# A change to a kernel

A Trainium2 kernel in raw Bass. Each change is traced through the code before it is run; then its result is given, and at the end why.

## The inputs

From the reference program:

~~~python
D_MODEL = 1024
BATCH = 1
SEQ = 256
DEPTH = 2
N_A_LAYERS = DEPTH // 2
N_B_LAYERS = DEPTH - N_A_LAYERS
D_FF = 2816
CONV_WIDTH = 3
N_HEADS = 16
N_KV_GROUPS = 4
HEADS_PER_GROUP = N_HEADS // N_KV_GROUPS
HEAD_DIM = D_MODEL // N_HEADS
N_BRANCH = 3
CMP_BLOCK = 32
CMP_STRIDE = 16
CMP_HIDDEN = 2 * HEAD_DIM
SLC_BLOCK = 64
N_SELECT = 16
WINDOW = 512
Q_BLOCK = 128
N_BUCKETS = 32
MAX_EXACT = N_BUCKETS // 2
MAX_DISTANCE = 4096
EPS = 1e-6
NEG = -1e30
BIG = 1e30
QBLK = 128
NORM_EPS = 1e-6
ROPE_BASE = 10000.0
MAX_POS_OFFSET = 4096
A_HEADS = 8
A_HEAD_DIM = 64
IDX_HEADS = 4
IDX_DIM = 64
DSA_TOPK = 256
A_WIDTH = A_HEADS * A_HEAD_DIM
B_HEADS = 4
B_QK_DIM = 64
B_V_DIM = 128
RET_CHUNK = 128
B_WIDTH = B_HEADS * B_V_DIM
C_HEADS = 4
C_QK_DIM = 64
C_V_DIM = 128
C_WIDTH = C_HEADS * C_V_DIM
D_HEADS = 8
D_NOPE_DIM = 64
D_ROPE_DIM = 32
D_V_DIM = 64
D_Q_LORA = 256
D_KV_LORA = 128
D_WIDTH = D_HEADS * D_V_DIM
EVEN_MIX_WIDTH = A_WIDTH + B_WIDTH
EVEN_IN = sum(EVEN_WIDTHS)
def setup_inputs(seed=0):
    out = dict(first_inputs(seed))
    for name, value in second_inputs(seed + 1).items():
        if name != "x":
            out[name + "_2"] = value
    return out
def setup_inputs(seed=0):
    import zlib
    import numpy as np
    out = dict(_drawn_inputs(seed))
    spreads = {}
    factors = {'ffn2_norm': 3.116,
     'attn_q_norm': 7.746,
     'kv_norm': 5.181,
     'k_norm': 7.448,
     'cmp_pe_k': 4.583,
     'post_norm_2': 3.446,
     'diff_subln_2': 6.727,
     'mla_q_norm_2': 8.0,
     'mla_kv_norm_2': 8.0}
    for name, (base, spread) in spreads.items():
        noise = np.random.default_rng([zlib.crc32(name.encode()), seed]).standard_normal(out[name].shape)
        drawn = base * np.exp(spread * noise) if base else spread * noise
        out[name] = __import__('jax').numpy.asarray(drawn.astype(out[name].dtype))
    for name, factor in factors.items():
        out[name] = (out[name] * factor).astype(out[name].dtype)
    return out
~~~

## The kernel

This version passes the check below. Parts that the changes do not touch are left out, as marked.

~~~python
from contextlib import ExitStack
import numpy as np
import concourse.bass as bass
from concourse import mybir
F32 = mybir.dt.float32
F32R = mybir.dt.float32r
BF16 = mybir.dt.bfloat16
I32 = mybir.dt.int32
ALU = mybir.AluOpType
ACT = mybir.ActivationFunctionType
AX = mybir.AxisListType.X
P = 128
T = 256
D = 1024
KT = D // P
# ... lines 16 to 26 left out
SQRT_D = 0.125
# ... lines 28 to 31 left out
C_ID, C_ONE, C_BLK, C_PB, C_PD, C_M, C_DEC, C_FRB, C_FRD, C_PM = (
# ... lines 33 to 36 left out
G_FFN1_0, G_FFN1_1, G_MIX_0, G_MIX_1, G_FFN2_0, G_FFN2_1, G_PRE_0, G_PRE_1, G_POST_0, G_POST_1, G_KV = range(11)
def shape_constants():
# ... lines 39 to 43 left out
    for m in range(P):
        lo = m % 64 < 32
        c[m + 32 if lo else m - 32, C_PB + m] = -1.0 if lo else 1.0
    for m in range(64, 96):
        lo = m < 80
# ... lines 49 to 80 left out
def build(nc, a, out):
    ctx = ExitStack()
    with ctx:
# ... lines 84 to 86 left out
        def S(name):
            if name not in sems:
                sems[name] = ctx.enter_context(nc.semaphore(name))
            return sems[name]
        raw_a = sb("raw_a", [P, 2, KT, T])
        raw_b = sb("raw_b", [P, 2, D])
        wah, wal = sb("wah", [P, 2, KT, T], F32R), sb("wal", [P, 2, KT, T], F32R)
        wbh, wbl = sb("wbh", [P, 2, D], F32R), sb("wbl", [P, 2, D], F32R)
        hres = sb("hres", [P, KT, T])
        sqs = sb("sqs", [P, 512])
        cst = sb("cst", [P, C_W])
        arena = sb("arena", [P, 44, T])
# ... lines 99 to 104 left out
        gains = par[:, 0:88].rearrange("p (g t) -> p g t", t=KT)
# ... lines 106 to 116 left out
        eps = sb("eps", [P, 1])
        lut = sb("lut", [P, 1])
        rt = sb("rt", [P, 512])
        rstd = sb("rstd", [P, 512])
        tmp = sb("tmp", [P, 2, 512])
        gate_hid = sb("gate_hid", [P, 4, T])
# ... lines 123 to 125 left out
        HN_AT = [T * t for t in range(KT - 1)] + [T * KT + 112, T * (KT - 1)]
        hnh, hnl = Tiles(hn_tiles, HN_AT), Tiles(hn_tiles, [2432 + at for at in HN_AT])
        rms = sb("rms", [P, T + 2])
        rtok, rln = rms[:, 0:2], rms[:, 2:T + 2]
# ... lines 130 to 133 left out
        rs = sb("rs", [P, 2 * ND, 2])
        gates = sb("gates", [P, 2, 48])
        widx = sb("widx", [P, 2, 4])
        iwT = tmp[64:68, 1, 0:T]
        gateT = tmp[0:48, 1, 0:T]
        hcmp = sb("hcmp", [P, 2, 60])
        hcmpT = arena[0:60, 0].rearrange("p (v c) -> p v c", v=2)
# ... lines 141 to 146 stand in the diff
            s = g % ND
            return pbuf[:, 2 * s:2 * s + 2, :] if s < 3 else tmp[:, :, 0:384]
        def two_banks(i, rows, w):
            return psum[0:rows, 512 * i:512 * (i + 2)].rearrange("p (b c) -> p b c", b=2)[:, :, 0:w]
        fscr = nc.dram_tensor("bias_rows", (P, 16, BW), F32, kind="Internal").ap()
        def acc(o):
            return bank[o // 2][:, (o % 2) * T:(o % 2 + 1) * T]
        ident = cst[:, C_ID:C_ID + P]
        blk1 = cst[:, C_BLK:C_BLK + P]
        one1 = cst[:, C_ONE:C_ONE + P]
        causal = cst[:, C_M:C_M + 384]
        xn = arena[:, 0:8, :].rearrange("p (a b) c -> p a (b c)", a=2)
        raw = arena[:, 0:4]
        raws = arena[:, 4:8]
        kT = arena[:, 8:12]
        kS = arena[:, 12:16]
        vn = arena[:, 16:20].rearrange("p (r t) c -> p r t c", r=2)
        qT = arena[:, 20:28]
# ... lines 165 to 170 stand in the diff
        iq, ik = arena[:, 16:18], arena[:, 18]
        bqk = arena[:, 19:23]
        bv = arena[:, 23:27].rearrange("p (t a) c -> p t (a c)", t=2)
        bg = arena[:, 27:31]
        score = arena[:, 31:33]
        relus = arena[:, 33:35], arena[:, 41:43]
        rot = arena[:, 35:39]
        dmask = arena[:, 39:41].rearrange("p a c -> p (a c)")[:, 0:384]
        cq, ck = arena[:, 0:4], arena[:, 4:8]
# ... lines 180 to 201 left out
        class Ring:
# ... lines 203 to 207 left out
            def wait_free(self, eng, i=0, u=0):
                eng.wait_ge(self.free, self.n + u + 1 + 2 * i)
# ... lines 210 to 216 left out
            def advance(self, chunks=1, parts=1):
                for c in range(chunks):
                    self.base[self.slot(c)] += 16 * parts
                self.n += chunks
# ... lines 221 to 274 left out
        for half in range(2):
# ... lines 276 to 279 left out
        for i, w in enumerate(("cmp_pe_k", "cmp_pe_v")):
            PARAMS.append((vecs[16 * i:16 * i + 16, 1, :], a[w].rearrange("(j b) d -> j (b d)", b=2)))
        PARAMS.append((w2v[:, :], a["cmp_w2_v"]))
        NPAR, NGAIN = len(PARAMS), 1
        OUT_ORDER = {"nsa": list(range(8)), "even": list(range(8)), "odd": [4, 5, 6, 7, 0, 1, 2, 3]}
        A0 = len(Q_COLS) % 2
        def row_tile(th, ta, i):
            if 2 <= i < 6:
# ... lines 288 to 294 stand in the diff
        def _(sp):
            wa, wb = Ring("a"), Ring("b")
            def load_in(f, i, u):
                wa.wait_free(sp, i, u)
                s = wa.slot(u)
                for g in range(2):
                    sp.dma_start(raw_a[:, s, :, g * P:(g + 1) * P], ffn_in[f][:, :, g, bass.ds(i * T + u * P, P)]
# ... lines 302 to 305 left out
            def load_ffn(f, extra={}):
                def load_out(i, u):
                    sp.wait_ge(S("b_lo"), wb.n + u + 1 + 2 * i)
                    s = wb.slot(u)
                    sp.dma_start(raw_b[:, s], ffn_out[f][:, bass.ds(i * 2 + u, 1), :].rearrange("p a c -> p (a c)")
                                 ).then_inc(wb.loaded[s], 16)
# ... lines 312 to 323 left out
            def load_conv():
                def load(i, u):
                    load_groups(i, u, 0, (0, 1))
                    sp.wait_ge(S("b_lo"), wb.n + u + 1 + 2 * i)
                    s = wb.slot(u)
                    sp.dma_start(raw_b[:, s], conv_out[:, bass.ds(i * 2 + u, 1), :].rearrange("p a c -> p (a c)")
                                 ).then_inc(wb.loaded[s], 16)
                    load_groups(i, u, 1, (2,))
                def load_groups(i, u, j, groups):
                    wa.wait_free(sp, 2 * i, 2 * u + j)
# ... lines 334 to 343 left out
            def load_a(dst, src):
                wa.wait_free(sp)
                s = wa.slot()
                sp.dma_start(dst(s), src).then_inc(wa.loaded[s], 16)
                wa.advance()
            def load_rows(w, order, between=lambda: None):
                v = kmaj(w)
                def load(c, sem):
                    sp.dma_start(row_tile(raw_b, raw_a, c), v[:, order[c], :]).then_inc(sem, 16)
                for c in range(2):
                    sp.wait_ge(S("b_lo"), wb.n + c + 1)
                    load(c, wb.loaded[c % 2])
                for c in range(2, 6):
                    sp.wait_ge(S("a_free"), wa.n + 1 + (c - 2) // 2)
                    load(c, S(f"row_loaded{c}"))
                between()
                for c in range(6, KT):
                    sp.wait_ge(S("b_lo"), wb.n + c - 3)
                    load(c, wb.loaded[c % 2])
            def rows_split(u):
                sp.wait_ge(S("b_lo"), wb.n + 2 * u + 6)
            for tt in range(2):
                sp.dma_start(xn[:, tt, :], a["x"][0, tt * P:(tt + 1) * P, :]).then_inc(S("x_loaded"), 16)
# ... lines 367 to 380 left out
            sp.wait_ge(S("bias_stored"), 128)
# ... lines 382 to 386 left out
            def later_diagonals():
                for u in range(2, 8):
                    sp.wait_ge(S("max_ready"), 3 * (u - 1))
# ... lines 390 to 394 left out
            wb.advance_rows()
            load_ffn(3)
            load_cols(even_w, EVEN_COLS)
            sp.wait_ge(S("rot_ready"), 1)
            sp.dma_start(uq, kmaj(a["mla_w_uq_2"][0])).then_inc(S("latent_w_loaded"), 16)
            sp.dma_start(ukv, a["mla_w_ukv_2"][0]).then_inc(S("latent_w_loaded"), 16)
            load_rows(a["w_out_even_2"][0], OUT_ORDER["even"])
            for u in range(2):
                rows_split(u)
# ... lines 404 to 417 stand in the diff
        def whole(b):
            return b[:, :].rearrange("p (t c) -> p t c", t=2)
        def fm(chunk, dst, silu_=False):
            return dict(chunk=chunk, kind="F", parts=[("F", 0, lambda w: w[:, 0:P], P), ("F", T, lambda w: w[:, P:T], P)],
                        moves=[(dst, whole, slice(0, P))],
                        silu=dst.rearrange("p t c -> p (t c)") if silu_ else None)
        def nat(chunk, col, n, dst, func=ACT.Copy):
            return dict(chunk=chunk, kind="N", parts=[("N", T * tt, lambda w: w[:, col:col + n], tt) for tt in range(2)],
                        moves=[(dst[:, tt], T * tt, n) for tt in range(2)], func=func, silu=None)
# ... lines 427 to 468 left out
        def nsa_duos():
            duos = []
            for pair in range(8):
# ... lines 472 to 476 left out
                duos.append(dict(kind="cmp", q=q, k=[kcT[r, g * NC:(g + 1) * NC] for r in rows],
                                 bias=tcmp[:, :].rearrange("p (i n h) -> p h i n", i=2, h=16)[:, 2 * pair:2 * pair + 2],
                                 scale=SQRT_D, v=[vc[:, g * 64:(g + 1) * 64]] * 2, rows=rows, coef=gate[0],
                                 first=True, last=False, **tile))
                for br in range(2):
                    src = [kT if (g % 2) == half else kS for half in range(2)]
                    duos.append(dict(kind="full", q=q, k=[src[i][rows[i], 2 * br + g // 2] for i in range(2)],
                                     bias=t384[:, pair % 2, :, :], scale=SQRT_D,
# ... lines 485 to 487 left out
        def even_duos():
            duos = []
            rows = [slice(0, 64), slice(64, P)]
            for pair in range(4):
                duos.append(dict(kind="full", q=[eq[r, pair] for r in rows], k=[ek[r, pair] for r in rows],
                                 bias=dmask[:, None, :].to_broadcast([P, 2, 384]), scale=SQRT_D,
# ... lines 494 to 496 left out
        def odd_duos():
            duos = []
            bias = causal[:, None, :].to_broadcast([P, 2, 384])
            rows = [slice(0, 64), slice(64, P)]
            for h in range(4):
                v = [cv[:, t, h * P:(h + 1) * P] for t in range(2)]
                duos.append(dict(kind="full", q=[cq[r, h] for r in rows], k=[ck[r, h] for r in rows], bias=bias,
                                 scale=SQRT_D, v=[v, v], rows=[slice(0, P)] * 2, coef="lambda", first=True, last=True,
                                 tile=h, unit=h, gate=None))
            for pair in range(4):
                hs = (2 * pair, 2 * pair + 1)
                duos.append(dict(kind="full", q=[q96[0:96, h] for h in hs], k=[k96[0:96, h] for h in hs], bias=bias,
                                 scale=96 ** -0.5, v=[[mv[:, t, h * 64:(h + 1) * 64] for t in range(2)] for h in hs],
# ... lines 510 to 522 left out
        TILE_COUNT = {"nsa": {c: c + 1 for c in range(8)}, "even": {0: 9, 1: 10, 2: 11, 3: 12, 4: 13, 5: 13, 6: 14, 7: 14},
                      "odd": {4: 15, 5: 16, 6: 17, 7: 18, 0: 19, 1: 19, 2: 20, 3: 20}}
        @block.tensor
        def _(pe):
            wb = Ring("b")
            n = dict(half=0, rn=0, sq=0, sqn=0, pj=0, ffn=0, hid=0, sa=0, tok=0, copy=0, res=RES, fold=0)
            mm = nc.tensor.matmul
            pe.sem_inc(wb.free, 2)
            def sum_squares(nacc, w, mat, src=None, dst=None):
                src = sqs[:, :] if src is None else src
                dst = bank[6] if dst is None else dst
                n["sq"] += 1
                pe.wait_ge(S("sq_ready"), n["sq"])
                if dst is bank[6]:
                    pe.wait_ge(S("rt_ready"), n["rn"])
                for t in range(nacc):
                    m = mm(dst[:, 0:w], mat, src[:, t * w:(t + 1) * w], start=t == 0, stop=t == nacc - 1)
# ... lines 540 to 554 stand in the diff
                    n["fold"] += 1
                    pe.wait_ge(S("fold_ready"), n["fold"])
                    m = mm(bank[7][:, T:2 * T], one1, sqm[:, 2 * j, :], start=j == 0, stop=j == 3)
                m.then_inc(S("ss_ready"), 1)
                n["rn"] += 1
                n["sqn"] += 4
            def turn_rms():
# ... lines 562 to 567 left out
            def first_chunk(dsts, cols):
                for k in range(KT):
                    pe.wait_ge(S("gh_ready"), n["hn"] + k + 1)
                    for i, (dst, c) in enumerate(zip(dsts, cols)):
                        wh, wl = c(k)
# ... lines 573 to 584 left out
            def add_rows(i, u, xh, xl, chunks, tiles=None, first=False):
                last = isinstance(i, int) and 2 * i + u == chunks - 1
                pe.wait_ge(S("b_lo"), wb.n + u + 3 + 2 * i)
                s = wb.slot(u)
                th, tl = tiles or (wbh[:, s], wbl[:, s])
                for o in range(KT):
                    c = slice(o * P, (o + 1) * P)
                    m = mm3(acc(o), th[:, c], tl[:, c], xh, xl, first and o % 2 == 0, last and o % 2 == 1)
                    if last and o % 2:
                        m.then_inc(S("acc_ready"), 1)
                    elif o == KT - 1:
                        m.then_inc(wb.free, 1)
# ... lines 597 to 605 left out
            def ffn(sums=True, extra=lambda: None, halves=False):
                def up(i, u):
                    if not (halves and i is FIRST and u == 0):
                        pe.wait_ge(S("a_lo"), n["sa"] + u + 1 + 2 * i)
# ... lines 610 to 643 left out
            def conv():
# ... lines 645 to 671 left out
                def after_first():
                    pe.wait_ge(S("res_ready"), n["res"])
# ... lines 674 to 678 left out
            def project(name, between=lambda chunk: None):
                jobs = JOBS[name]
                for idx, job in enumerate(jobs):
                    chunk = job["chunk"]
                    pe.wait_ge(S("a_lo"), n["sa"] + chunk + 1)
# ... lines 684 to 688 left out
                    if n["pj"] >= 2:
                        (wait_finished if ALL_JOBS[n["pj"] - 2]["kind"] == "N" else wait_scaled)(pe, n["pj"] - 1)
                    if idx == 0:
# ... lines 692 to 697 left out
                        pe.wait_ge(S("res_ready"), n["res"])
# ... lines 699 to 715 left out
                n["sa"] += len(COLS[name])
            def mix_out(name):
                pe.wait_ge(S("rt_ready"), n["rn"])
                for i, c in enumerate(OUT_ORDER[name]):
                    if c in TILE_COUNT[name]:
                        pe.wait_ge(S("tile_ready"), TILE_COUNT[name][c])
                    add_rows(i // 2, i % 2, hnh[:, c, :], hnl[:, c, :], KT,
# ... lines 723 to 728 stand in the diff
                for st in range(M + LAG + 1):
                    between(st)
                    if st < M:
                        g, du = d0 + st, duos[st]
                        x0 = 2 * (g % 2)
                        q, k = du["q"], du["k"]
# ... lines 735 to 766 left out
                    if st >= LAG + 1:
# ... lines 768 to 770 left out
                        o, v_, first, last = bank[4 + gu % 2], du["v"], du["first"], du["last"]
# ... lines 772 to 877 left out
            def retention_scores(heads):
                for h in heads:
# ... lines 880 to 885 left out
                    mm(b[:, T:384], k[:, P:T], q[:, P:T], start=True, stop=True).then_inc(S("ret_s"), 1)
# ... lines 887 to 896 left out
            def even_between(c):
# ... lines 898 to 903 left out
                elif c == 4:
                    wait_scaled(pe, PJ["q"] + 4)
                    pe.wait_ge(S("rt_ready"), n["rn"])
# ... lines 907 to 916 left out
                elif c == 7:
                    wait_finished(pe, PJ["q"] + 6)
                    pe.wait_ge(S("rt_ready"), n["rn"])
# ... lines 920 to 923 left out
                elif c == 10:
                    pe.wait_ge(S("ret_out"), 4)
                    for j in range(2):
                        x = mm(bank[2 + j][:, :], one1, bqk[:, 2 * j:2 * j + 2, :], start=True, stop=True)
                    x.then_inc(S("gn_sum"), 1)
                elif c in (12, 13):
                    sum_squares(1, 512, one1)
            project("even", even_between)
            wait_scaled(pe, PJ["even"])
# ... lines 933 to 940 stand in the diff
                elif c == 3:
                    sum_squares(1, T, one1)
                elif c == 4:
                    wait_scaled(pe, PJ["even"] + 3)
                    mm(bank[7][64:96, 0:T], cst[64:96, C_PD + 64:C_PD + 96], dkr[64:96, :], start=True, stop=True
                       ).then_inc(S("dkr_swap"), 1)
# ... lines 947 to 955 left out
                elif c == 6:
                    pe.wait_ge(S("rt_ready"), n["rn"])
# ... lines 958 to 970 left out
                elif c == 8:
                    for j in range(4):
                        pe.wait_ge(S("k96_evac"), j + 1)
                        mm(bank[j][0:96, :], cst[0:96, C_PD:C_PD + 96], q96[0:96, 2 * j:2 * j + 2, :],
                           start=True, stop=True).then_inc(S("q96_swap"), 1)
            project("odd", odd_between)
            pe.wait_ge(S("odd_in"), 1)
            def sum_heads(st):
                if st in (9, 10):
# ... lines 980 to 1003 stand in the diff
            n = dict(rn=0, pj=0, ffn=0, acc=0, mix=0)
            wa, wb = Ring("a"), Ring("b")
            n["sa"] = 0
            act.dma_start(cst[:, 0:C_BLK], a["consts"][:, 0:C_BLK]).then_inc(S("const_loaded"), 16)
            for dst, src in PARAMS[:NGAIN]:
                act.dma_start(dst, src).then_inc(S("gains_loaded"), 16)
            def hi_a(parts=1, w=T, i=0, u=0):
                wa.wait_loaded(act, i, u, parts)
                s = (n["sa"] + u) % 2
                act.activation(wah[:, s, :, 0:w], raw_a[:, wa.slot(u), :, 0:w], ACT.Copy).then_inc(S("a_hi"), 1)
            def hi_b(i=0, u=0):
                wb.wait_loaded(act, i, u)
                act.wait_ge(wb.free, wb.n + u + 1 + 2 * i)
                s = wb.slot(u)
                act.activation(wbh[:, s], raw_b[:, s], ACT.Copy).then_inc(S("b_hi"), 1)
            def hi_row(c):
                if c < 2:
                    act.wait_ge(wb.loaded[c], wb.base[c] + 16)
                    act.wait_ge(wb.free, wb.n + c + 1)
                elif c < 6:
                    act.wait_ge(S(f"row_loaded{c}"), 16 * (n["mix"] + 1))
                else:
                    act.wait_ge(wb.loaded[c % 2], wb.base[c % 2] + 32)
                    act.wait_ge(wb.free, wb.n + c - 3)
                act.activation(row_tile(wbh, wah, c), row_tile(raw_b, raw_a, c), ACT.Copy).then_inc(S("b_hi"), 1)
# ... lines 1029 to 1043 left out
            def squares(srcs, dst=None):
                dst = sqs[:, :] if dst is None else dst
                at = 0
                act.wait_ge(S("ss_ready"), n["rn"])
# ... lines 1048 to 1051 left out
            def take_root(w, inv, dst=None, used=0, src=None):
                dst = rt if dst is None else dst
                src = bank[6] if src is None else src
                act.wait_ge(S("ss_ready"), n["rn"] + 1)
                act.wait_ge(S("rt_used"), n["rn"] - used)
                act.activation(dst[:, 0:w], src[:, 0:w], ACT.Sqrt, bias=eps[:, 0:1], scale=inv
                               ).then_inc(S("rt_ready"), 1)
                n["rn"] += 1
# ... lines 1060 to 1077 stand in the diff
            def last_tile_again(g):
                t = KT - 1
                act.activation(hnh[:, KT, :], hres[:, t, :], ACT.Copy, scale=gains[:, g, t:t + 1]
                               ).then_inc(S("copy_hi"), 1)
            def wait_residual(t):
                act.wait_ge(S("res_ready"), RES * n["res"] + (t + 1 if t < 2 else t // 2 + 2))
            def square_residual(j):
                act.activation(sqm[:, 2 * j:2 * j + 2, :].rearrange("p t c -> p (t c)"),
                               hres[:, 2 * j:2 * j + 2, :].rearrange("p t c -> p (t c)"), ACT.Square
                               ).then_inc(S("sqn_ready"), 1)
            def deferred_norm(g):
                act.wait_ge(S("ss_ready"), n["rn"])
# ... lines 1090 to 1098 left out
            def root_pairs():
                act.wait_ge(S("ss_ready"), n["rn"] + 1)
                act.wait_ge(S("rt_used"), n["rn"])
                act.activation(rt[:, 0:T], bank[7][:, T:2 * T], ACT.Sqrt, bias=eps[:, 0:1], scale=1.0 / D
                               ).then_inc(S("rt_ready"), 1)
                n["rn"] += 1
            def ffn(g, after, sums=True, tasks={}, first=lambda: None, root_first=False):
                hi_b()
                def step(i, u, more_a=True, more_b=True, last=None):
                    gs = (n["ffn"] + u) % 2
                    act.wait_ge(S("gs_ready"), n["ffn"] + u + 3 + 2 * i)
                    act.activation(silu[:, gs, :], tmp[:, gs, 0:T], ACT.Silu).then_inc(S("silu_ready"), 1)
# ... lines 1111 to 1209 left out
            def attend(name, behind=lambda st: None):
                duos = STAGES[name]
                M, d0 = len(duos), DBASE[name]
                for st in range(M + LAG + 2):
# ... lines 1214 to 1231 left out
                    if st < M:
# ... lines 1233 to 1237 left out
                        else:
                            for m in range(2):
                                r, p = 2 * (g % ND) + m, probs(g)[:, m]
                                for lo, hi, i in ((0, T, 1), (T, 384, 0)):
                                    x = act.activation(p[:, lo:hi], p[:, lo:hi], ACT.Exp, scale=-1.0,
                                                       bias=nmx[:, r, i:i + 1], accum_out=sm[:, r, i:i + 1])
# ... lines 1244 to 1300 left out
            def copy_compressed():
                act.wait_ge(S("cmp_turned"), 1)
                for v in range(2):
                    act.activation(hcmp[:, v, :], bank[7 - v][:, T:T + 60], ACT.Copy).then_inc(S("hcmp_ready"), 1)
# ... lines 1305 to 1327 left out
            def even_between(c):
# ... lines 1329 to 1332 left out
                if c in (4, 6):
                    for h in (c - 4, c - 3):
# ... lines 1335 to 1337 left out
                        act.activation(relus[h % 2], bank[h % 2][:, :].rearrange("p (t c) -> p t c", t=2), ACT.Relu,
                                       scale=1.0 / 16).then_inc(S("relu_ready"), 1)
                elif c in (7, 9):
                    for h in ((0, 1) if c == 7 else (2, 3)):
                        act.wait_ge(S("ret_o"), h + 1)
                        act.activation(bqk[:, h, :], bank[6 + h % 2][:, 0:T], ACT.Copy).then_inc(S("ret_out"), 1)
                if c in (12, 13):
                    take_root(512, 1.0 / P, (rt, sqs)[c - 12], c - 12)
                if c in (11, 12):
                    j = c - 11
                    act.wait_ge(S("gn_centered"), j + 1)
                    squares([(bqk[:, 2 * j:2 * j + 2, :].rearrange("p t c -> p (t c)"), 512)])
            project("even", even_between)
            wait_scaled(act, n["pj"])
            mix_first()
# ... lines 1353 to 1359 stand in the diff
                    wait_scaled(act, PJ["even"] + 2)
                    squares([(dq[:, 0:2, :].rearrange("p t c -> p (t c)"), 512)])
                elif c == 2:
                    take_root(T, 1.0 / 256)
                    squares([(dq[:, 2, :], T)])
                elif c == 3:
# ... lines 1366 to 1369 left out
                elif c == 5:
                    for j in range(4):
                        act.wait_ge(S("q96_mm"), j + 1)
                        act.activation(q96[0:96, 2 * j:2 * j + 2, :].rearrange("p t c -> p (t c)"),
                                       bank[j][0:96, :], ACT.Copy).then_inc(S("q96_evac"), 1)
                elif c == 6:
                    act.wait_ge(S("mv_mm"), 1)
                    for tt in range(2):
                        act.activation(mv[:, tt, :], bank[6 + tt][:, :], ACT.Copy).then_inc(S("mv_evac"), 1)
                elif c == 7:
                    for j in range(4):
                        act.wait_ge(S("k96_mm"), j + 1)
                        act.activation(k96[0:64, 2 * j:2 * j + 2, :].rearrange("p t c -> p (t c)"),
                                       bank[j][0:64, :], ACT.Copy).then_inc(S("k96_evac"), 1)
            project("odd", odd_between)
            mix_first()
            def c_norm(st):
                if st in (7, 9):
                    j = (st - 7) // 2
                    act.wait_ge(S("c_out"), j + 1)
                    squares([(cq[:, 2 * j:2 * j + 2, :].rearrange("p t c -> p (t c)"), 512)], (sqs[:, :], rstd[:, :])[j])
                elif st in (10, 11):
# ... lines 1392 to 1407 stand in the diff
            v.sem_inc(S("conv_ready"), 2)
            def inverse_root(w):
                v.wait_ge(S("rt_ready"), n["rn"] + 1)
                link(v.reciprocal(rstd[:, 0:w], rt[:, 0:w]))
                v.sem_inc(S("rt_used"), 1)
                n["rn"] += 1
            def inverse_rms(tokens=False):
                v.wait_ge(S("rt_ready"), n["rn"] + 1)
                link(v.reciprocal(rln, rt[:, 0:T]))
                v.sem_inc(S("rt_used"), 1)
                if tokens:
                    v.sem_inc(S("rms_ready"), 1)
                n["rn"] += 1
            def lo_a(w=T, i=0, u=0):
                v.wait_ge(S("a_hi"), n["sa"] + u + 1 + 2 * i)
                s = (n["sa"] + u) % 2
                v.tensor_tensor(wal[:, s, :, 0:w], raw_a[:, (n["ra"] + u) % 2, :, 0:w],
                                wah[:, s, :, 0:w].bitcast(F32), ALU.subtract).then_inc(S("a_lo"), 1)
                v.wait_ge(S("a_lo"), n["sa"] + u + 1 + 2 * i)
                v.sem_inc(S("a_free"), 1)
# ... lines 1428 to 1432 left out
            def gained_lo(g, tiles=range(KT)):
                for t in tiles:
                    n["gh"] += 1
                    v.wait_ge(S("gh_ready"), n["gh"])
                    v.scalar_tensor_tensor(hnl[:, t, :], hres[:, t, :], gains[:, g, t:t + 1],
                                           hnh[:, t, :].bitcast(F32), ALU.mult, ALU.subtract
                                           ).then_inc(S("hn_ready"), 1)
# ... lines 1440 to 1442 left out
            def project(name, between=lambda chunk: None):
                jobs = JOBS[name]
                for c in range(len(COLS[name])):
# ... lines 1446 to 1448 left out
                    for job in jobs:
# ... lines 1450 to 1452 left out
                        if job["kind"] == "F":
                            v.wait_ge(S("pj_ready"), n["pj"])
# ... lines 1455 to 1469 left out
            def residual(scale, g=None):
                for lo, hi in RESIDUALS:
                    if lo != 1:
                        n["acc"] += 1
                        v.wait_ge(S("acc_ready"), n["acc"])
                    h = hres[:, lo:hi, :].rearrange("p t c -> p (t c)")
                    o = bank[lo // 2][:, lo % 2 * T:lo % 2 * T + (hi - lo) * T]
                    v.scalar_tensor_tensor(h, o, scale, h, ALU.mult, ALU.add).then_inc(S("res_ready"), 1)
                v.sem_inc(wb_free, 1)
# ... lines 1479 to 1511 stand in the diff
                n["copy"] += 1
                def step(i, u, more=True):
                    hs, gs = (n["hid"] + u) % 2, (n["ffn"] + u) % 2
                    v.wait_ge(S("gu_ready"), n["ffn"] + u + 1 + 2 * i)
                    v.tensor_tensor(tmp[:, gs, :].rearrange("p (g c) -> p g c", g=2),
                                    bank[4 + gs][:, :].rearrange("p (g c) -> p g c", g=2),
                                    rln[:, None, :].to_broadcast([P, 2, T]), ALU.mult).then_inc(S("gs_ready"), 1)
# ... lines 1519 to 1525 left out
                for c in range(head):
                    step(c // 2, c % 2)
                    if c == 0:
                        v.wait_ge(S("copy_hi"), n["copy"])
# ... lines 1530 to 1549 left out
            def conv(after):
                r2 = rstd[:, 0:T]
                link(v.memset(tmp[:, 0, 0:2], 0.0))
                def first_lows(half):
                    k, s = slice(4 * half, 4 * half + 4), n["sa"] % 2
                    v.wait_ge(*((S("half_hi"), 1) if half == 0 else (S("a_hi"), n["sa"] + 1)))
                    x = v.tensor_tensor(wal[:, s, k, :], raw_a[:, n["ra"] % 2, k, :], wah[:, s, k, :].bitcast(F32),
                                        ALU.subtract)
                    if half:
                        x.then_inc(S("a_lo"), 1)
                        v.wait_ge(S("a_lo"), n["sa"] + 1)
                        v.sem_inc(S("a_free"), 1)
# ... lines 1562 to 1590 left out
                    v.tensor_tensor(wal[:, s, :, 0:w], raw_a[:, (n["ra"] + j) % 2, :, 0:w],
                                    wah[:, s, :, 0:w].bitcast(F32), ALU.subtract).then_inc(S("a_lo"), 1)
# ... lines 1593 to 1611 left out
            def attend(name, between=lambda st: None, behind=lambda st: None):
# ... lines 1613 to 1615 left out
                for st in range(M + back):
# ... lines 1617 to 1637 left out
                            link(v.scalar_tensor_tensor(p, s_, du["scale"], du["bias"], ALU.mult, ALU.add))
# ... lines 1639 to 1675 left out
                    if st >= back and duos[st - back]["last"]:
# ... lines 1677 to 1680 left out
                        src = bank[4 + (u0_ + du["unit"]) % 2][:, 0:T]
# ... lines 1682 to 1693 left out
                            v.sem_inc(S("tile_ready"), 1)
                        elif name != "odd" or tile >= 4:
                            v.wait_ge(S("o_evac"), u0_ + du["unit"] + 1)
                            split(hnh[:, tile, :], hnl[:, tile, :], dst).then_inc(S("tile_ready"), 1)
# ... lines 1698 to 1800 left out
                        v.sem_inc(S("rt_used"), 1)
# ... lines 1802 to 1839 left out
                v.sem_inc(S("rt_used"), 1)
# ... lines 1841 to 1846 left out
            SPANS = {1: (0, T), 0: (T, P)}
            def best(tt, rounds):
                lo, w = SPANS[tt]
# ... lines 1850 to 1903 left out
                x.then_inc(S("tile_ready"), 1)
# ... lines 1905 to 1909 left out
            def rotate_queries(j):
                v.wait_ge(S("q96_swap"), j + 1)
                q2 = q96[r, 2 * j:2 * j + 2, :]
                turned = tmp[r, 0, :].rearrange("p (t c) -> p t c", t=2)
# ... lines 1914 to 1917 left out
            def odd_between(c):
                if c == 0:
# ... lines 1920 to 1923 left out
                    v.sem_inc(S("lam_in"), 1)
# ... lines 1925 to 1934 left out
                elif c == 4:
                    v.wait_ge(S("dkr_swap"), 1)
                    link(v.tensor_tensor(tmp[r, 0, 0:T], bank[7][r, 0:T], rope[r, 3, :], ALU.mult))
                    v.sem_inc(S("dkr_turned"), 1)
# ... lines 1939 to 1952 left out
            wait_scaled(v, PJ["odd"])
            wait_finished(v, PJ["even"] + 9)
            v.wait_ge(S("mv_evac"), 2)
            v.sem_inc(S("odd_in"), 1)
            def c_norm(j):
                v.wait_ge(S("rt_ready"), n["rn"] + (1, 2)[j == 0])
                link(v.reciprocal(rstd[:, 0:512], (rt, sqs)[j][:, 0:512]))
                v.sem_inc(S("rt_used"), 1)
# ... lines 1961 to 1963 left out
                link(v.scalar_tensor_tensor(c2, c2, gsub[:, 0:1], rstd[:, :], ALU.mult, ALU.mult))
                link(v.scalar_tensor_tensor(c2, c2, 1.0 - LAM_INIT, g2, ALU.mult, ALU.mult))
                for t in (2 * j, 2 * j + 1):
                    x = split(hnh[:, t, :], hnl[:, t, :], cq[:, t, :])
                x.then_inc(S("tile_ready"), 1)
            attend("odd")
# ... lines 1970 to 1978 stand in the diff
            n = dict(b=0, sa=0, sqn=0)
            def fold_squares():
                for j in range(4):
                    g.wait_ge(S("sqn_ready"), n["sqn"] + j + 1)
                    g.tensor_tensor(sqm[:, 2 * j, :], sqm[:, 2 * j, :], sqm[:, 2 * j + 1, :], ALU.add
                                    ).then_inc(S("fold_ready"), 1)
                n["sqn"] += 4
            def after_first_a(name):
                g.wait_ge(S("a_lo"), n["sa"] + 2)
# ... lines 1988 to 1993 left out
            def lo_b(i=0, u=0):
                g.wait_ge(S("b_hi"), n["b"] + u + 1 + 2 * i)
                s = (n["b"] + u) % 2
                low_quarters(wbl[:, s], raw_b[:, s], wbh[:, s]).then_inc(S("b_lo"), 1)
# ... lines 1998 to 2003 left out
            for dst, src in PARAMS[NGAIN:6]:
                g.dma_start(dst, src).then_inc(S("norms_loaded"), 16)
            g.wait_ge(S("rb_one"), 1)
            g.dma_start(lamp[:, :, :], a["diff_lambda_2"].to_broadcast([P, 4, 64])).then_inc(S("lamp_loaded"), 16)
            fold_squares()
            after_first_a("ffn")
            for c in range(FC):
# ... lines 2011 to 2013 left out
                if c % 2 and c < 16:
                    q = slice(8 * (c - 1), 8 * (c + 1))
                    g.dma_start(fscr[q].rearrange("q h m -> h q m"),
                                frow[0:16, None, 0:BW].to_broadcast([16, 16, BW])).then_inc(S("bias_stored"), 16)
# ... lines 2018 to 2031 left out
            for w in range(2):
                for gr in range(4):
                    for b in range(2):
                        src = raw if gr % 2 == b else raws
# ... lines 2036 to 2053 left out
            def mix(name):
                attend(name)
                for c in range(POOL_LOWS[name]):
                    g.wait_ge(S("b_hi"), n["b"] + c + 1)
                    low_quarters(row_tile(wbl, wal, c), row_tile(raw_b, raw_a, c), row_tile(wbh, wah, c)
                                 ).then_inc(S("b_lo"), 1)
# ... lines 2060 to 2063 left out
            g.wait_ge(S("kT_ready"), 1)
            for d in range(2):
                g.dma_start(kS[64 * d:64 * d + 64], kT[64 - 64 * d:128 - 64 * d]).then_inc(S("swap_kT"), 16)
            n["sa"] += len(Q_COLS)
            mix("nsa")
            fold_squares()
            after_first_a("ffn")
# ... lines 2071 to 2077 stand in the diff
         "conv_w_in", "conv_w", "conv_w_out", "attn_w_q", "attn_q_norm", "attn_w_o", "kv_norm", "w_kv", "k_norm",
         "cmp_pe_k", "cmp_pe_v", "cmp_w1_k", "cmp_w2_k", "cmp_w1_v", "cmp_w2_v", "rel_bias", "positions_2",
         "pre_norm_2", "post_norm_2", "w_in_even_2", "w_out_even_2", "w_in_odd_2", "diff_lambda_2",
         "diff_subln_2", "mla_q_norm_2", "mla_kv_norm_2", "mla_w_uq_2", "mla_w_ukv_2", "w_out_odd_2"]
def kernel(**inputs):
    import concourse.bacc as bacc
# ... lines 2084 to 2095 left out
~~~

## The check

Each version is built for the chip and then run in the instruction-level simulator with its race detector on. The run must end, and the outputs must be finite and agree with the reference within bounds. A version can fail by a data race, a semaphore race, a deadlock, NaN or inf, wrong values, a read of memory that it has not written, or a refusal by the build. The simulator fills memory that was never written with NaN and refuses most reads of bytes that still belong to an earlier tile.

## Change 1, to the kernel above

~~~diff
--- before.py
+++ after.py
@@ -141,6 +141,7 @@
         kcT = lamj[:, 0:60]
         vc = sb("vc", [NC, T])
         top8 = sb("top8", [P, 8])
+        part_sums, token_sums, token_roots = top8[:, 0:4], top8[:, 4:6], top8[:, 6:8]
         psum = ctx.enter_context(nc.psum_tensor("psum", [P, 8 * 512], F32))
         bank = [psum[:, 512 * i:512 * (i + 1)] for i in range(8)]
         def probs(g):
@@ -165,6 +166,9 @@
         blk = arena[:, 28:36].rearrange("p a c -> p (a c)")[:, 0:1920].rearrange("p (v j c) -> p v j c", v=2, j=16)
         frow = t384[:, :, :, :].rearrange("p a b c -> p (a b c)")
         sqm = arena[:, 36:44]
+        turned_in = sqm.rearrange("p (j t) c -> p j (t c)", t=2)
+        gain_row = gate_hid[:, :, :].rearrange("p a c -> p (a c)")
+        with_gain = arena[:, 8:16].rearrange("p (j t) c -> p j (t c)", t=2)
         eq, ek = arena[:, 0:4], arena[:, 4:8]
         ev = arena[:, 8:12].rearrange("p (t a) c -> p t (a c)", t=2)
         eg = arena[:, 12:16]
@@ -288,7 +292,9 @@
                 return ta[:, (A0 + (i - 2) // 2) % 2, 4 * (i % 2):4 * (i % 2) + 4, :].rearrange("p k t -> p (k t)")
             return th[:, i % 2]
         RES = 5
-        Y_BANK = (4, 5, 7, 6)
+        TURN_BANK = (6, 7, 0, 1)
+        def turned(t):
+            return bank[TURN_BANK[t // 2]][:, t % 2 * T:(t % 2 + 1) * T]
         POOL_LOWS = {"nsa": 2, "even": 7, "odd": 6}
         block = ctx.enter_context(nc.Block())
         @block.sync
@@ -404,14 +410,13 @@
                 load_cols(odd_w, ODD_COLS[u:u + 1])
             wb.advance_rows()
             load_cols(odd_w, ODD_COLS[2:])
-            load_rows(a["w_out_odd_2"][0], OUT_ORDER["odd"])
+            def load_gain_row():
+                sp.wait_ge(S("k96_evac"), 4)
+                sp.dma_start(gain_row, a["post_norm_2"][1:2, :].to_broadcast([P, D])).then_inc(S("gain_row_loaded"), 16)
+            load_rows(a["w_out_odd_2"][0], OUT_ORDER["odd"], load_gain_row)
             for j in range(4):
-                half, tt = j // 2, j % 2
-                c = slice(half * 512, (half + 1) * 512)
-                if j == 2:
-                    sp.wait_ge(S("y_third"), 1)
-                else:
-                    sp.wait_ge(S("y_copied"), min(j + 1, 3))
+                tt, c = j // 2, slice(j % 2 * 512, (j % 2 + 1) * 512)
+                sp.wait_ge(S("y_done"), j + 1)
                 sp.dma_start(out[0, tt * P:(tt + 1) * P, c], xn[:, tt, c]).then_inc(S("y_stored"), 16)
             sp.wait_ge(S("y_stored"), 64)
             sp.wait_ge(S("bias_stored"), 128)
@@ -540,15 +545,6 @@
                 m.then_inc(S("ss_ready"), 1)
                 n["rn"] += 1
             n["hn"] = 0
-            def sum_residual():
-                pe.wait_ge(S("rt_ready"), n["rn"])
-                for j in range(4):
-                    n["half"] += 1
-                    pe.wait_ge(S("half_ready"), n["half"])
-                    m = mm(bank[6][:, 0:T], one1, sqm[:, 2 * j, :], start=j == 0, stop=j == 3)
-                m.then_inc(S("ss_ready"), 1)
-                n["rn"] += 1
-                n["sqn"] += 4
             def sum_pairs():
                 pe.wait_ge(S("rt_ready"), n["rn"])
                 for j in range(4):
@@ -723,6 +719,27 @@
                              (row_tile(wbh, wah, i), row_tile(wbl, wal, i)), i == 0)
                 n["res"] += RES
                 wb.advance(KT)
+            def mix_out_tokens(name):
+                pe.wait_ge(S("rt_ready"), n["rn"])
+                for i, c in enumerate(OUT_ORDER[name]):
+                    if c in TILE_COUNT[name]:
+                        pe.wait_ge(S("tile_ready"), TILE_COUNT[name][c])
+                    pe.wait_ge(S("b_lo"), wb.n + i + 3)
+                    th, tl = row_tile(wbh, wah, i), row_tile(wbl, wal, i)
+                    last = i == KT - 1
+                    for j in range(4):
+                        t, w = slice(j // 2 * P, (j // 2 + 1) * P), slice(j % 2 * 512, (j % 2 + 1) * 512)
+                        m = mm3t(bank[j][:, :], hnh[:, c, t], hnl[:, c, t], th[:, w], tl[:, w], i == 0, last)
+                        if last:
+                            m.then_inc(S("acc_ready"), 1)
+                    if not last:
+                        m.then_inc(wb.free, 1)
+                n["res"] += RES
+                wb.advance(KT)
+            def mm3t(dst, xh, xl, wh, wl, start, stop):
+                mm(dst, xh, wh, start=start, stop=False)
+                mm(dst, xl, wh, start=False, stop=False)
+                return mm(dst, xh, wl, start=False, stop=stop)
             def attend(name, between=lambda st: None):
                 duos = STAGES[name]
                 M, d0, u0_ = len(duos), DBASE[name], UBASE[name]
@@ -933,8 +950,15 @@
             wait_finished(pe, PJ["even"])
             pe.wait_ge(S("dsa_in"), 1)
             attend("even")
-            mix_out("even")
-            sum_residual()
+            mix_out_tokens("even")
+            for t in range(KT):
+                if t % 4 == 0:
+                    pe.wait_ge(S("first_scaled"), t // 4 + 1)
+                    pe.wait_ge(S("second_scaled"), t // 4 + 1)
+                for tt in range(2):
+                    x = pe.transpose(turned(t)[:, tt * P:(tt + 1) * P],
+                                     turned_in[:, 2 * tt + t // 4, t % 4 * P:(t % 4 + 1) * P], ident)
+                x.then_inc(S("turned_back"), 1)
             def odd_between(c):
                 if c == 2:
                     sum_squares(2, T, one1)
@@ -980,24 +1004,12 @@
                     pe.wait_ge(S("max_ready"), DBASE["odd"] + 7)
                     sum_squares(1, 512, one1, (sqs[:, :], rstd[:, :])[st - 9], bank[st - 9])
             attend("odd", sum_heads)
-            mix_out("odd")
-            sum_residual()
+            mix_out_tokens("odd")
             for j in range(4):
-                half, tt = j // 2, j % 2
-                if Y_BANK[j] == 6:
-                    pe.wait_ge(S("rt_ready"), n["rn"])
                 for t in range(4):
-                    mm(bank[Y_BANK[j]][:, t * P:(t + 1) * P], hres[:, 4 * half + t, tt * P:(tt + 1) * P], ident,
-                       start=t == 0, stop=False)
-            for half in range(2):
-                for t in range(4):
-                    pe.wait_ge(S("y_part"), 4 * half + t + 1)
-                    for tt in range(2):
-                        x = mm(bank[Y_BANK[2 * half + tt]][:, t * P:(t + 1) * P],
-                               arena[:, 8 + 4 * half + t, tt * P:(tt + 1) * P], ident,
-                               start=False, stop=t == 3)
-                        if t == 3:
-                            x.then_inc(S("y_ready"), 1)
+                    x = pe.transpose(bank[4 + j][:, t * P:(t + 1) * P],
+                                     hres[:, j % 2 * 4 + t, j // 2 * P:(j // 2 + 1) * P], ident)
+                x.then_inc(S("ht_ready"), 1)
         @block.scalar
         def _(act):
             link = Link(act, "act_link")
@@ -1060,18 +1072,17 @@
             def root(srcs, w, inv):
                 squares(srcs)
                 take_root(w, inv)
-            n["res"] = n["pn"] = 0
-            def root_residual(src, wait):
+            n["res"] = n["pn"] = n["tn"] = 0
+            def token_norm(acc0):
                 act.wait_ge(S("ss_ready"), n["rn"])
                 for j in range(4):
-                    wait(j)
-                    act.activation(sqm[:, 2 * j:2 * j + 2, :].rearrange("p t c -> p (t c)"), src(j), ACT.Square
-                                   ).then_inc(S("sqn_ready"), 1)
-                act.wait_ge(S("ss_ready"), n["rn"] + 1)
-                act.wait_ge(S("rt_used"), n["rn"])
-                act.activation(rt[:, 0:T], bank[6][:, 0:T], ACT.Sqrt, bias=eps[:, 0:1], scale=1.0 / D
-                               ).then_inc(S("rt_ready"), 1)
-                n["rn"] += 1
+                    act.wait_ge(S("acc_ready"), acc0 + j + 1)
+                    act.activation(sqm[:, 2 * j:2 * j + 2, :].rearrange("p t c -> p (t c)"), bank[j][:, :], ACT.Square,
+                                   accum_out=part_sums[:, j:j + 1]).then_inc(S("part_squared"), 1)
+                n["tn"] += 1
+                act.wait_ge(S("token_summed"), n["tn"])
+                act.activation(token_roots, token_sums, ACT.Sqrt, bias=eps[:, 0:1], scale=1.0 / D
+                               ).then_inc(S("token_rooted"), 1)
             def gained(g, t):
                 act.activation(hnh[:, t, :], hres[:, t, :], ACT.Copy, scale=gains[:, g, t:t + 1]
                                ).then_inc(S("gh_ready"), 1)
@@ -1353,7 +1364,11 @@
             attend("even")
             mix_rest("odd")
             load_root()
-            root_residual(lambda j: bank[j][:, :], lambda j: act.wait_ge(S("acc_ready"), 4 * 6 + j + 1))
+            token_norm(4 * 6)
+            act.wait_ge(S("token_scale"), 1)
+            for h in range(2):
+                act.activation(turned_in[:, h, :], bank[h][:, :], ACT.Copy, scale=rtok[:, 0:1]
+                               ).then_inc(S("first_scaled"), 1)
             deferred_norm(G_PRE_1)
             def odd_between(c):
                 if c == 1:
@@ -1392,16 +1407,11 @@
                     take_root(512, 1.0 / P, (rt, sqs)[st - 10], st - 10, bank[st - 10])
             attend("odd", c_norm)
             mix_rest()
-            root_residual(lambda j: bank[j][:, :], lambda j: act.wait_ge(S("acc_ready"), 4 * 7 + j + 1))
-            for j in (0, 1, 3):
-                half, tt = j // 2, j % 2
-                act.wait_ge(S("y_ready"), j + 1)
-                act.activation(xn[:, tt, half * 512:(half + 1) * 512], bank[Y_BANK[j]][:, :], ACT.Copy
-                               ).then_inc(S("y_copied"), 1)
+            token_norm(4 * 7)
         @block.vector
         def _(v):
             link = Link(v, "dve_link")
-            n = dict(rn=0, ffn=0, hid=0, acc=0, sa=0, ra=0, gh=0, sqn=0, pj=0, copy=0)
+            n = dict(rn=0, ffn=0, hid=0, acc=0, sa=0, ra=0, gh=0, sqn=0, pj=0, copy=0, tn=0)
             v.sem_inc(S("a_free"), 2)
             v.sem_inc(S("hid_ready"), 2)
             v.sem_inc(S("gs_ready"), 2)
@@ -1479,33 +1489,44 @@
                 if g is not None:
                     gained_lo(g)
                     n["sqn"] += 4
-            def post_residual(g, following=None, last=False):
+            def token_inverse():
+                n["tn"] += 1
+                v.wait_ge(S("part_squared"), 4 * n["tn"])
+                v.tensor_tensor(token_sums, part_sums[:, 0:4:2], part_sums[:, 1:4:2], ALU.add
+                                ).then_inc(S("token_summed"), 1)
+                v.wait_ge(S("token_rooted"), n["tn"])
+                link(v.reciprocal(rtok, token_roots))
+                v.sem_inc(S("token_scale"), 1)
+            def post_residual(g, following):
                 n["acc"] += 4
-                for j in range(4):
-                    n["sqn"] += 1
-                    v.wait_ge(S("sqn_ready"), n["sqn"])
-                    v.tensor_tensor(sqm[:, 2 * j, :], sqm[:, 2 * j, :], sqm[:, 2 * j + 1, :], ALU.add
-                                    ).then_inc(S("half_ready"), 1)
                 v.wait_ge(S("acc_ready"), n["acc"])
                 v.sem_inc(wb_free, 1)
-                inverse_root(T)
-                if last:
-                    for t in range(KT):
-                        v.scalar_tensor_tensor(arena[:, 8 + t, :], acc(t), gains[:, g, t:t + 1], rstd[:, 0:T],
-                                               ALU.mult, ALU.mult).then_inc(S("y_part"), 1)
-                    return
+                token_inverse()
+                for h in range(2):
+                    v.tensor_scalar(turned_in[:, 2 + h, :], bank[2 + h][:, :], rtok[:, 1:2], None, ALU.mult
+                                    ).then_inc(S("second_scaled"), 1)
                 for lo, hi in RESIDUALS:
-                    j = lo // 2
                     for t in range(lo, hi):
-                        x = v.scalar_tensor_tensor(tmp[:, j % 2, t % 2 * T:(t % 2 + 1) * T], acc(t),
-                                                   gains[:, g, t:t + 1], rstd[:, 0:T], ALU.mult, ALU.mult)
-                    link(x)
-                    h = hres[:, lo:hi, :].rearrange("p t c -> p (t c)")
-                    v.tensor_tensor(h, h, tmp[:, j % 2, lo % 2 * T:lo % 2 * T + (hi - lo) * T], ALU.add
-                                    ).then_inc(S("res_ready"), 1)
-                if following is not None:
-                    gained_lo(following)
-                    n["sqn"] += 4
+                        v.wait_ge(S("turned_back"), t + 1)
+                        x = v.scalar_tensor_tensor(hres[:, t, :], turned(t), gains[:, g, t:t + 1], hres[:, t, :],
+                                                   ALU.mult, ALU.add)
+                    x.then_inc(S("res_ready"), 1)
+                gained_lo(following)
+                n["sqn"] += 4
+            def output():
+                v.wait_ge(S("gain_row_loaded"), 16)
+                for j in range(4):
+                    n["acc"] += 1
+                    v.wait_ge(S("acc_ready"), n["acc"])
+                    x = v.tensor_tensor(with_gain[:, j, :], bank[j][:, :], gain_row[:, j % 2 * 512:(j % 2 + 1) * 512],
+                                        ALU.mult)
+                link(x)
+                token_inverse()
+                for j in range(4):
+                    v.wait_ge(S("ht_ready"), j + 1)
+                    v.scalar_tensor_tensor(xn[:, j // 2, j % 2 * 512:(j % 2 + 1) * 512], with_gain[:, j, :],
+                                           rtok[:, j // 2:j // 2 + 1], bank[4 + j][:, :], ALU.mult, ALU.add
+                                           ).then_inc(S("y_done"), 1)
             def ffn(g, after, sums=True, tasks={}):
                 if sums:
                     inverse_rms()
@@ -1970,9 +1991,7 @@
             for j in range(2):
                 c_norm(j)
             mix_rest("odd")
-            post_residual(G_POST_1, last=True)
-            v.wait_ge(S("y_ready"), 3)
-            v.tensor_copy(xn[:, 0, 512:1024], bank[Y_BANK[2]][:, :]).then_inc(S("y_third"), 1)
+            output()
         @block.gpsimd
         def _(g):
             g.sem_inc(S("b_lo"), 2)
@@ -2071,7 +2090,6 @@
             rows(FC)
             fold_squares()
             mix("even")
-            n["sqn"] += 4
             fold_squares()
             mix("odd")
 NAMES = ["x", "ffn1_norm", "ffn1_w_in", "ffn1_w_out", "mix_norm", "ffn2_norm", "ffn2_w_in", "ffn2_w_out",
~~~

### Trace

1. Hunks in order.
- Names: `part_sums`, `token_sums`, `token_roots` in `top8`. `turned_in` views `sqm` (arena 36:44), `gain_row` views `gate_hid`, `with_gain` views arena 8:16.
- `Y_BANK` goes; `TURN_BANK = (6, 7, 0, 1)` and `turned(t)` arrive.
- sync: the gain row load is placed between rows 5 and 6; stores wait on `y_done`.
- PE: `sum_residual` goes; `mix_out_tokens` makes tokens the output partitions in banks 0 to 3. 16 transposes for even (`turned_back`) and 16 for odd (`ht_ready`).
- ACT: `root_residual` becomes `token_norm`, plus `first_scaled`; the y copies go.
- DVE: `token_inverse`, a new `post_residual`, and `output`.
- Pool: one `n["sqn"] += 4` goes.

2. Does the token product have the right shapes? `mm3t(bank[j], hnh[:, c, t], ..., th[:, w])` has 128 tokens as stationary columns and 512 moving columns. Bank j holds token tile j//2 and column half j%2. One product fills one 2 KiB bank, which the Trainium skill's PSUM page permits. `start` is set at i = 0 only, over the whole bank, and the three partial products then accumulate. `acc_ready` rises by 4 in total, one per bank at i = 7, as before. For i = 0..6 `wb.free` rises once; `v.sem_inc(wb_free, 1)` supplies the eighth in even. `output` omits it, but no weight load follows odd.

3. Token sums: `part_sums[:, 0:4:2]` is banks 0 and 2, and `[:, 1:4:2]` is banks 1 and 3. The addition gives tokens 0..127 in column 0 and 128..255 in column 1. Root and reciprocal keep two columns. Even: `part_squared` 4, `token_summed` 1, `token_rooted` 1, `token_scale` 1. Odd: 8, 2, 2, 2. The sums were written before `part_squared` reached 4. Closed.

4. Do the counters survive the removal? `ss_ready`, `rt_ready`, `rt_used` and `n["rn"]` each lose one trip at each residual on PE, ACT and DVE alike. `sqn_ready` loses 4 at each residual. DVE loses its loop count and Pool loses its skip of 4, while `deferred_norm` still makes 4 for `fold_squares`. The values agree.

5. Even, before the transposes. ACT squares banks 0..3 into `sqm`, raising `part_squared` to 4. After `token_scale` 1, ACT writes `turned_in[:, 0]` and `[:, 1]` from banks 0 and 1. DVE writes `turned_in[:, 2]` and `[:, 3]` from banks 2 and 3 after `part_squared` 4. Both rewrites of the squares are ordered. The two engines use different banks.

6. Transpose indices: t = 0 waits for both scaled counts at 1 and reads indices 0 and 2, columns 0..127, into bank 6 columns 0..255. t = 4 waits for both at 2, reads indices 1 and 3, and writes bank 0; the ACT read of bank 0 is done. t = 7 writes bank 1 columns 256..511. The fp32 transposes keep their dtype. Values come out right.

7. Who may touch bank 6 between t = 0 and t = 1? PE raises `turned_back` to 1 after t = 0 and goes on with no wait to t = 1, which writes bank 6 columns 256..511. DVE passes `v.wait_ge(S("turned_back"), t + 1)` at 1 and reads `turned(0)`, bank 6 columns 0..255. Nothing orders that read with the t = 1 write. Banks 7, 0 and 1 repeat this at t = 2/3, 4/5 and 6/7. The PSUM page states that a TensorE write and a VectorE read of one bank and quadrant at once collide even at disjoint columns. The old `residual` waits once per completed bank; this loop waits per half bank. The suspicion holds.

8. Who overwrites `turned_in` after DVE accepts the first tiles? `square_residual(0)` writes `sqm[:, 0:2, :]`, all 512 columns of `turned_in[:, 0]`. PE reads columns 256..511 of it at t = 2 and 3. `wait_residual(1)` needs only two `res_ready` increments, which imply `turned_back` 2. If the square of pair 0 follows that wait, it is unordered with the t = 2 and 3 reads. In that order pair 1 would write `turned_in[:, 1]` after `turned_back` 4, while t = 4..7 may still read it. The body of `deferred_norm` is left out, so its exact wait is not visible; the residual counts and pairwise squares point to that order. Step 7 does not depend on it.

9. Does the next PSUM use overtake DVE's reads of `turned`? `sum_pairs` writes bank 7 columns 256..511. `first_chunk` waits for `gh_ready` of all eight tiles, which would follow every residual read if it precedes `sum_pairs`. Its placement is left out, so this is left unclaimed.

10. `output`, j = 0: DVE waits for `acc_ready` and reads `bank[0]` for `with_gain`. `token_norm` on ACT waits for the same count and reads `bank[0]` for Square. Neither waits for the other; j = 1..3 repeat this. The PSUM page includes ScalarE-read against VectorE-read in collisions on one bank and quadrant. This is a second bank conflict, printed in full.

11. Remaining places. `gain_row` is [128, 1024] floats, the size of `gate_hid`, and DVE waits for 16 before reading it. `with_gain` covers arena 8:16, as the old final products did. The final value is (bank × gain) × token scale + transposed `hres`, in the token layout of `xn`. Transposes j = 0..3 go to banks 4..7, each read only after its own `ht_ready`. Stores wait for `y_done` j + 1. Indices close.

12. Forecast: arithmetic and counts hold. What remains is missing order: PE writing the other half of a bank that DVE reads, ACT and DVE reading one bank together in `output`, and probably ACT squares over PE's transpose source. The first met is in even's `post_residual`, where the two accesses are unordered on every schedule. The forecast is a data race or bank conflict, with doubt left over how strictly disjoint halves are judged.

Verdict before the run: it fails with a data race (chance of passing: 24 in 100).

### Result

The version failed with a data race.

~~~text
PsumBankConflict: PSUM bank conflict (core 0): DVE READ(psum) and the earlier PE WRITE(psum) both use PSUM bank 6, partitions 0-31, and nothing orders them: the earlier instruction is PE instruction #9191 and engine DVE is only synchronized with PE instructions through #9189.
Prior Instruction I-5780 :  PE Matmult out=[dt.float32@psum_set+3456:[[4096, 128], [1, 128]]] in=[dt.float32@cst_set:[[2563, 128], [1, 128]], dt.float32@arena_set+10368:[[11264, 128], [1, 128]]] start_tensor_calc=True stop_tensor_calc=True is_transpose=True tile_size=(128, 128) tile_position=(0, 0)  update:S[turned_back]++1
Current Instruction I-9991 : DVE TensorScalarPtr wait:S[turned_back]>=1 out=[dt.float32@hres_set:[[2048, 128], [1, 256]]] in=[dt.float32@psum_set+3072:[[4096, 128], [1, 256]], dt.float32@par_set+64:[[160, 128], [1, 1]], dt.float32@hres_set:[[2048, 128], [1, 256]]] op0=AluOpType.mult reverse0=False op1=AluOpType.add reverse1=False apply_transpose=False is_tensor_scalar_addr=False is_scalar_tensor_tensor=True is_tensor_tensor_scan=False negate_second_output=False  update:S[res_ready]++1
~~~

## Trying a fix

Step 7 found it: DVE I-9991 waits for `turned_back` 1 and reads bank 6 (offset 3072), while PE I-5780 writes offset 3456 there, the `t = 1` transpose. Steps 10 and 8 name the siblings mended too, the latter likely, since `deferred_norm` is partly left out.

~~~diff
--- before.py
+++ after.py
@@ -1370,4 +1370,5 @@
                 act.activation(turned_in[:, h, :], bank[h][:, :], ACT.Copy, scale=rtok[:, 0:1]
                                ).then_inc(S("first_scaled"), 1)
+            act.wait_ge(S("turned_back"), KT)
             deferred_norm(G_PRE_1)
             def odd_between(c):
@@ -1508,5 +1509,5 @@
                 for lo, hi in RESIDUALS:
                     for t in range(lo, hi):
-                        v.wait_ge(S("turned_back"), t + 1)
+                        v.wait_ge(S("turned_back"), t // 2 * 2 + 2)
                         x = v.scalar_tensor_tensor(hres[:, t, :], turned(t), gains[:, g, t:t + 1], hres[:, t, :],
                                                    ALU.mult, ALU.add)
@@ -1519,4 +1520,5 @@
                     n["acc"] += 1
                     v.wait_ge(S("acc_ready"), n["acc"])
+                    v.wait_ge(S("part_squared"), 4 * n["tn"] + j + 1)
                     x = v.tensor_tensor(with_gain[:, j, :], bank[j][:, :], gain_row[:, j % 2 * 512:(j % 2 + 1) * 512],
                                         ALU.mult)
~~~

Waits at 2, 4, 6 and 8 put both writes of a bank before its reads; `part_squared` 5 to 8 puts each ACT read before DVE's; `turned_back` 8 puts every transpose before ACT's squares. The transposes wait for nothing later, so no deadlock arises, and no increment is added. The main doubt is left-out code: where `sum_pairs` writes bank 7, the banks of `first_chunk`, and what else lies in `gate_hid`. Chance of passing: 77 in 100.

The patched version passed the check.

The run confirms the waits together, though not on a chip. The second and third hunks cure the PE/DVE and ACT/DVE bank conflicts. The first, the wait on ACT before `deferred_norm`, rests on a guess at that function's body, as the try's "likely" admits. It may order more than needed: nothing in `deferred_norm` can now start before the last transpose is done. No hunk was tested alone. No further place to mend shows in the printed lines.

## Why change 1 failed

The count's granularity is wrong: one increment stands for half a bank. The Trainium skill's PSUM page decides the case: two engines may not use one bank and quadrant at once, even on disjoint columns.

Before the change `post_residual` read banks 0 to 3 only after the full `acc_ready` count, when PE had finished them. Its four `sqn_ready` waits also put ACT's squares before DVE's reads. In `output` the change dropped that second order, and the rule covers reads against reads.

A chip would be harmed if the accesses coincide: the page gives a `PSUM_COLLISION` error and mostly wrong data for the reader.

The trace in hindsight. The forecast was right. Step 7 decided it, with exactly the pair named.

The doubt in step 12 about disjoint halves is settled for the checker: they conflict.

Step 10's second fault follows from the printed waits, though the failing run stopped before reporting it. In the patched version `n["tn"]` is 1 at that point, so DVE waits for `part_squared` 5 to 8, and ACT has finished each bank first.

Step 8, and "probably" in step 12, rested on the left-out body of `deferred_norm`. The patched version waits for `turned_back` 8 before it, so its pass does not show whether that race was real; left-out lines may already have ordered the squares. Step 9 also depended on left-out lines.

To carry over. When transposes place two tiles in one PSUM bank and the reader waits on a per-tile count, check that each wait covers every PE write into that bank and quadrant that nothing else orders against the read. Check also whether two engines released by the same count read one bank and quadrant with nothing to order them, since reads against reads collide too.
